# A change to a kernel

A Trainium2 kernel in Tile. Each change is traced through the code before it is run; then its result is given, and at the end why.

## The inputs

From the reference program:

~~~python
D_MODEL = 1024
BATCH = 1
SEQ = 128
DEPTH = 2
DEC_BATCH = 1
DEC_SEQ = 512
PAST_LEN = 128
GRID_W = 64
N_MIXERS = 2
N_POOL_LAYERS = (DEPTH + 1) // 2
N_RET_LAYERS = DEPTH // 2
POOL_WINDOWS = (2, 4, 8, 16)
POOL_GROUPS = 4
POOL_GC = D_MODEL // POOL_GROUPS
RET_HEADS = 4
RET_DK = D_MODEL // RET_HEADS
RET_DV = 2 * RET_DK
RET_HK = RET_HEADS * RET_DK
RET_HV = RET_HEADS * RET_DV
RET_IN = 2 * RET_HK + 2 * RET_HV
RET_CHUNK = 128
D_FF = 4 * D_MODEL
ROPE_BASE = 10000.0
NORM_EPS = 1e-6
GN_EPS = 1e-5
N_MOD = 6
kernel_name = "hybrid_pool_retention_diffusion_step"
_drawn_inputs = setup_inputs
def setup_inputs(seed: int = 0) -> dict:
    key = jax.random.key(seed)
    ks = jax.random.split(key, 20)
    f32 = jnp.float32
    nrm = lambda k, s: jax.random.normal(k, s, f32)
    return {
        "x_prompt": nrm(ks[0], (BATCH, SEQ, D_MODEL)),
        "x_sample": nrm(ks[1], (DEC_BATCH, DEC_SEQ, D_MODEL)),
        "state_ret": 0.5 * nrm(ks[2], (DEC_BATCH, N_RET_LAYERS, 2, RET_HEADS, RET_DK, RET_DV)),
        "c": nrm(ks[3], (DEC_BATCH, D_MODEL)),
        "c_ctx": nrm(ks[4], (D_MODEL,)),
        "w_ada": 0.5 * D_MODEL ** -0.5 * nrm(ks[5], (DEPTH, D_MODEL, N_MOD * D_MODEL)),
        "b_ada": 0.01 * nrm(ks[6], (DEPTH, N_MOD * D_MODEL)),
        "norm_mix_w": 1.0 + 0.05 * nrm(ks[7], (DEPTH, D_MODEL)),
        "norm_mlp_w": 1.0 + 0.05 * nrm(ks[8], (DEPTH, D_MODEL)),
        "pool_w": POOL_GC ** -0.5 * nrm(ks[9], (N_POOL_LAYERS, POOL_GROUPS, POOL_GC, POOL_GC)),
        "pool_b": 0.01 * nrm(ks[10], (N_POOL_LAYERS, POOL_GROUPS, POOL_GC)),
        "pool_scale": 1.0 + 0.1 * nrm(ks[11], (N_POOL_LAYERS, D_MODEL)),
        "ret_w_in": D_MODEL ** -0.5 * nrm(ks[12], (N_RET_LAYERS, D_MODEL, RET_IN)),
        "ret_decay": 5.0 + jnp.arange(RET_HEADS, dtype=f32)[None, None, :]
                     + 0.1 * nrm(ks[13], (N_RET_LAYERS, 2, RET_HEADS)),
        "ret_gn_w": 1.0 + 0.05 * nrm(ks[14], (N_RET_LAYERS, RET_HEADS, RET_DV)),
        "ret_w_out": RET_HV ** -0.5 * nrm(ks[15], (N_RET_LAYERS, RET_HV, D_MODEL)),
        "mlp_w1": D_MODEL ** -0.5 * nrm(ks[16], (DEPTH, D_MODEL, D_FF)),
        "mlp_w2": D_FF ** -0.5 * nrm(ks[17], (DEPTH, D_FF, D_MODEL)),
        "final_norm_w": 1.0 + 0.05 * nrm(ks[18], (D_MODEL,)),
    }
def setup_inputs(seed=0):
    import zlib
    import numpy as np
    out = dict(_drawn_inputs(seed))
    spreads = {}
    factors = {'pool_b': 6.821, 'ret_gn_w': 6.481}
    for name, (base, spread) in spreads.items():
        noise = np.random.default_rng([zlib.crc32(name.encode()), seed]).standard_normal(out[name].shape)
        drawn = base * np.exp(spread * noise) if base else spread * noise
        out[name] = __import__('jax').numpy.asarray(drawn.astype(out[name].dtype))
    for name, factor in factors.items():
        out[name] = (out[name] * factor).astype(out[name].dtype)
    return out
~~~

## The kernel

This version passes the check below. Parts that the changes do not touch are left out, as marked.

~~~python
from contextlib import ExitStack
import numpy as np
import concourse.bass as bass
import concourse.tile as tile
from concourse import mybir
from concourse._compat import with_exitstack
F32 = mybir.dt.float32
F32R = mybir.dt.float32r
I16 = mybir.dt.int16
I32 = mybir.dt.int32
AF = mybir.ActivationFunctionType
ALU = mybir.AluOpType
AX = mybir.AxisListType
PSUM = bass.MemoryType.PSUM
D = 1024
KD = D // 128
SEQ = 128
LAT = 512
GRID_W = 64
ROWS = LAT // GRID_W
DFF = 4096
HEADS = 4
DK = 256
DV = 512
# ... lines 25 to 27 left out
TOK = LAT + SEQ
HALF = TOK // 2
HALVES = (slice(0, HALF), slice(HALF, TOK))
PARTS = (((0, slice(0, HALF)),), ((0, slice(0, LAT - HALF)), (1, slice(LAT - HALF, HALF))))
C_ID = 0
C_ROPE = 128
C_N = C_ROPE + 4 * (ROWS + GRID_W)
# ... lines 35 to 40 left out
PLAN = ("a2 l a4 v a5 a5 w0 a2 w1 a2 w2 a2 w3 a2 w4 a2 w5 a2 w6 a2 w7",
        "a1", "a1", "a1", "a1", "a1", "a1", "a1", "a1")
LAG = 1
FIRST = "x x x x x"
LATE = (False, True)
TURN = 5
BACK = 5
OTHER = (0, 0)
# ... lines 49 to 54 stand in the diff
         ((), ()))
def constants():
    half, quarter = DK // 2, DK // 4
    freqs = np.float32(10000.0) ** (-np.arange(quarter, dtype=np.float32) / np.float32(quarter))
    freqs = freqs.astype(np.float32)
    tab = np.zeros((128, C_N), np.float32)
    tab[:, C_ID:C_ID + 128] = np.eye(128, dtype=np.float32)
    col = C_ROPE
    for scale in (1.0, DK ** -0.5):
        for n in (ROWS, GRID_W):
            ang = np.arange(n, dtype=np.float32)[None, :] * freqs[:, None]
            c, s = np.cos(ang), np.sin(ang)
            tab[:, col:col + n] = np.concatenate([c, c], 0) * scale
            tab[:, col + n:col + 2 * n] = np.concatenate([-s, s], 0) * scale
            col += 2 * n
# ... lines 70 to 74 left out
    inv = np.zeros((4, TOK), np.float32)
    for g, w in enumerate(WINDOWS):
# ... lines 77 to 85 left out
    return tab, win, inv
@with_exitstack
def hybrid_kernel(ctx: ExitStack, tc: tile.TileContext, x_prompt, x_sample, state_ret, c, c_ctx, w_ada, b_ada,
                  norm_mix_w, norm_mlp_w, pool_w, pool_b, pool_scale, ret_w_in, ret_decay, ret_gn_w, ret_w_out,
                  mlp_w1, mlp_w2, final_norm_w, tab, win, inv, y_prompt, y_sample, new_state):
    nc = tc.nc
    V, S, G, T = nc.vector, nc.scalar, nc.gpsimd, nc.tensor
    uid = [0]
    def nm(s):
        uid[0] += 1
        return f"{s}_{uid[0]}"
    const = ctx.enter_context(tc.tile_pool(name="const", bufs=1))
    xp = ctx.enter_context(tc.tile_pool(name="xp", bufs=1))
    hp = ctx.enter_context(tc.tile_pool(name="hp", bufs=1))
# ... lines 100 to 112 stand in the diff
        return hi, lo
    def rsqrt(y, v, t):
        V.tensor_scalar(y.bitcast(I32), v.bitcast(I32), 1, None, ALU.logical_shift_right)
        V.tensor_scalar(y.bitcast(I32), y.bitcast(I32), -1.0, float(0x5f3759df), ALU.mult, ALU.add)
        V.tensor_tensor(t, y, y, ALU.mult)
        V.tensor_tensor(t, t, v, ALU.mult)
        V.scalar_tensor_tensor(t, t, -10.0 / 3.0, t, ALU.add, ALU.mult)
# ... lines 120 to 124 left out
    def load(src, shape, st=None):
        if not st:
            pool, n = extra[0] if extra else (wst, 2)
            if extra:
                extra.append(extra.pop(0))
            st = pool.tile([128, 2048], F32, tag="wst", name=nm("wst"), bufs=n)
        st = st.rearrange("p (a b) -> p a b", a=shape[0])
        nc.sync.dma_start(out=st, in_=src.rearrange("(k p) n -> p k n", p=128))
        return st
    def split_w(src, sub=V, pool=wsp):
        k, n = src.shape[1:]
        if pool is wsp:
            hi, lo = (pool.tile([128, 1024], F32R, tag=e, name=nm(e), bufs=4) for e in ("whi", "wlo"))
        else:
            both = pool.tile([128, 2048], F32, tag="both", name=nm("both"), bufs=4).bitcast(F32R)
            hi, lo = both[:, 0:1024], both[:, 1024:2048]
        hi, lo = (z.rearrange("p (k n) -> p k n", k=k) for z in (hi, lo))
        return split(src, hi, lo, sub)
    def weights(src, pools=(wsp,), other=0):
        k = src.shape[0] // 128
        wide = 1024 // k
        raw, parts = {}, {}
        def get(j):
            i = j * 128 // wide
            if i not in parts:
                if i // 2 not in raw:
                    raw[i // 2] = load(src[:, i // 2 * 2 * wide:(i // 2 + 1) * 2 * wide], (k, 2 * wide))
                parts[i] = split_w(raw[i // 2][:, :, i % 2 * wide:(i % 2 + 1) * wide], sub=G if i < other else V,
                                   pool=pools[i % len(pools)])
            o = j * 128 % wide
            return [z[:, :, o:o + 128] for z in parts[i]]
        return get
    def mm3(out, w, a, first, last, more=False):
        (wh, wl), (ah, al) = w, a
        T.matmul(out, wh, ah, start=first, stop=False, skip_group_check=more)
        T.matmul(out, wh, al, start=False, stop=False, skip_group_check=more)
        T.matmul(out, wl, ah, start=False, stop=last, skip_group_check=more)
    def gemm(ws, act, h, mid=None):
        out = [bank()[:, 0:HALF] for _ in ws]
        for k in range(len(act)):
# ... lines 165 to 171 stand in the diff
    fp0 = first.__enter__()
    rc = fp0.tile([16, 128], F32, name="rc")
    nc.scalar.dma_start(out=rc[0:8], in_=c.rearrange("a (n p) -> (a n) p", p=128))
    nc.gpsimd.dma_start(out=rc[8:16], in_=c_ctx.rearrange("(n p) -> n p", p=128))
    tab_sb = const.tile([128, C_N], F32, name="tab_sb")
    nc.scalar.dma_start(out=tab_sb[:, 0:C_ROPE], in_=tab[:, 0:C_ROPE])
# ... lines 178 to 185 stand in the diff
    S.activation(cs, pc[:, 0:16].rearrange("p (c k) -> p k c", c=2), AF.Silu)
    c4 = const.tile([128, KD, 4], F32, name="c4")
    V.memset(c4, 0.0)
    V.tensor_copy(c4[:, :, 0:2], cs)
    chl = const.tile([128, KD, 4], F32R, name="chl")
    V.tensor_copy(chl[:, :, 0:2], cs)
    V.tensor_tensor(chl[:, :, 2:4], cs, chl[:, :, 0:2].bitcast(F32), ALU.subtract)
    vec = const.tile([128, 168], F32, name="vec")
    O_MIX, O_MLP, O_PB, O_PS, O_FN, O_GN, O_B = 0, 16, 32, 40, 48, 56, 72
    def vectors():
        r0 = fp0.tile([72, 128], F32, name="r0")
        r1 = fp0.tile([96, 128], F32, name="r1")
        for o, src in ((O_MIX, norm_mix_w), (O_MLP, norm_mlp_w), (O_PB, pool_b), (O_PS, pool_scale),
                       (O_FN, final_norm_w), (O_GN, ret_gn_w)):
            names = " ".join("abc"[:len(src.shape)])
            flat = src.rearrange(f"{names} -> ({names})") if len(src.shape) > 1 else src
            n = flat.shape[0] // 128
            nc.scalar.dma_start(out=r0[o:o + n, :], in_=flat.rearrange("(n p) -> n p", p=128))
        nc.scalar.dma_start(out=r1, in_=b_ada.rearrange("l (n p) -> (l n) p", p=128))
        pv = bank()
        T.transpose(pv[:, 0:72], r0, ident[0:72, 0:72])
        T.transpose(pv[:, 72:168], r1, ident[0:96, 0:96])
        V.tensor_copy(vec, pv[:, 0:168])
    mod = [[const.tile([128, KD, 2], F32, name=f"mod{i}_{m}") for m in range(6)] for i in range(2)]
    ready = set()
    room = [None, None]
    def ada(works, lag):
# ... lines 213 to 237 left out
        def sums(acc, w, kk):
# ... lines 239 to 253 left out
        def issue():
            place, args = queue.pop(0)
# ... lines 256 to 260 left out
        def load_all():
            for i, m, _ in works:
                for q in range(2):
                    for p in range(0, 4, 2):
                        col = m * D + q * 512
                        yield load(w_ada[i, p * 256:p * 256 + 512, col:col + 512], (4, 512), room[0] and room[0]())
        half, loads, pieces = set(), [], load_all()
# ... lines 268 to 299 left out
    def ada_sums(works, place):
        for i, m in works:
            for q in range(4):
                col = m * D + q * 256
                w = load(w_ada[i, :, col:col + 256], (8, 256))
                acc = place()
                for k in range(KD):
# ... lines 307 to 313 left out
                pt = bank()
                for j in range(2):
                    for k in range(2):
                        T.transpose(pt[:, (2 * j + k) * 128:(2 * j + k + 1) * 128], acc[j][:, k * 128:(k + 1) * 128], ident)
                V.tensor_reduce(mod[i][m][:, q * 2:q * 2 + 2, :], pt.rearrange("p (j n k) -> p n j k", j=2, n=2),
                                axis=AX.X, op=ALU.add)
            ob = O_B + i * 48 + m * KD
            V.tensor_tensor(mod[i][m], mod[i][m], vec[:, ob:ob + KD].unsqueeze(2).to_broadcast([128, KD, 2]), ALU.add)
            ready.add((i, m))
    def stepper(gen):
        def step(n=1, until=None):
            while n if until is None else until not in ready:
                try:
                    next(gen)
                except StopIteration:
                    return
                n -= 1
        return step
    def scale_of(i, m, o):
        a = const.tile([128, KD, 2], F32, name=nm("a"))
# ... lines 334 to 340 stand in the diff
            self.acc, self.ones, self.n, self.eps = None, ones, 0, eps
            self.late = [] if late else None
            self.v = self.r = None
        def add(self, *ts):
            first = self.n == 0
            sq = tmp.tile([128, HALF], F32, tag="sqacc", name=nm("sqacc"), bufs=2) if first else th()
            o = 0
            for t in ts:
                S.activation(sq[:, o:o + t.shape[-1]], t, AF.Square)
                o += t.shape[-1]
            if self.late is not None:
                if first:
                    V.tensor_scalar(sq, sq, self.eps, None, ALU.add)
                self.late.append(sq)
                self.total(BACK)
            elif first:
                self.acc = sq
            elif self.n == 1:
                V.scalar_tensor_tensor(self.acc, sq, self.eps, self.acc, ALU.add, ALU.add)
            else:
                V.tensor_tensor(self.acc, self.acc, sq, ALU.add)
            self.n += 1
        def total(self, left):
            while len(self.late) > left:
                start = self.v is None
                if start:
                    self.v = bank()[:, 0:HALF]
                T.matmul(self.v, self.ones, self.late.pop(0), start=start, stop=left == 0 and not self.late)
        def rstd(self):
# ... lines 370 to 377 left out
            y = tmp.tile([128, HALF], F32, tag="rstd", name=nm("rstd"), bufs=2)
# ... lines 379 to 382 left out
        return [hp.tile([128, TOK], dt, tag=f"h{d}{e}", name=nm(f"h{d}{e}")) for e in "hl"]
# ... lines 384 to 393 left out
        for j, cols in PARTS[h]:
# ... lines 395 to 403 left out
        for j, cols in PARTS[h]:
            x = xT[d][:, HALVES[h]][:, cols]
            V.scalar_tensor_tensor(x, ps[:, cols], gate[:, d, j:j + 1], x, ALU.mult, ALU.add)
    def tail(product, gate, along):
        sqs = [Squares(ones_d, NORM_EPS * D / 128) for _ in range(2)]
        for h in range(2):
            for n in range(KD):
                ps = product(n, h)
                if h == 1:
                    along(n, sqs[0])
                add_to_x(n, h, ps, gate)
                sqs[h].add(xT[n][:, HALVES[h]])
        along(KD, sqs[0])
        return sqs[1]
    def normed(norm):
        r, splits = [], []
        def along(n, sq):
            if n == 0:
                r.append(sq.rstd())
                return
            splits.append(norm(0, n - 1, r[0]))
            for part in splits[:-1] if n < KD else splits:
                part()
            del splits[:-1]
        return along
    def follow(sq, norm, items):
# ... lines 430 to 432 left out
        out = products(items[0], 0, lambda: r.append(sq.rstd()))
        splits = []
        for d in range(KD):
            splits.append(norm(1, d, r[0]))
            if d:
                splits[d - 1]()
        splits[-1]()
        items[0][2](0, out)
        for h in range(2):
# ... lines 442 to 447 stand in the diff
        astep = stepper(ada([(0, m, modes) for m, modes in zip((1, 0, 2, 4, 3), MODES)], LAG))
        ss = pp.tile([128, 8], F32, name="ss")
        rs = pp.tile([128, 8], F32, name="rs")
        r2 = pp.tile([128, 8], F32, name="r2")
        xt = []
        for word in FIRST.split():
            if word[0] == "a":
                astep(int(word[1:]))
            else:
                i = len(xt)
                xt.append(pp.tile([128, D], F32, name=f"xt{i}"))
                nc.sync.dma_start(out=xt[i], in_=toks[i])
        for i in range(5):
            junk = wsp.tile([128, D], F32R, tag="whi", name=nm("junk"))
            S.activation(junk, xt[i], AF.Square, accum_out=ss[:, i:i + 1])
        def turned(i, copy):
            for b in range(2):
                ps = bank()
                for d in range(4):
                    o = (b * 4 + d) * 128
                    T.transpose(ps[:, d * 128:(d + 1) * 128], xt[i][:, o:o + 128], ident)
                copy(xall[:, b * 4:b * 4 + 4, i * 128:i * 128 + 128], ps.rearrange("p (d t) -> p d t", d=4))
# ... lines 470 to 473 left out
        for i in range(3, 5):
            turned(i, S.copy)
# ... lines 476 to 493 left out
        def pooled(d):
            if not a0:
                astep(until=(0, 0))
                a0.append(scale_of(0, 1, O_MIX))
# ... lines 498 to 501 left out
            cols = slice(d * 128, (d + 1) * 128)
            sub = slice(d % 2 * 128, d % 2 * 128 + 128)
            ps, pq, pr = bank(), bank(), bank()
            for i in range(4):
                T.transpose(ps[:, i * 128:(i + 1) * 128], xt[i][:, cols], ident)
            T.transpose(pq[:, 0:128], xt[4][:, cols], ident)
            for i in range(4):
# ... lines 509 to 512 left out
                for e, z in enumerate((xh, xl)):
                    T.matmul(pr[:, lo * GRID_W:hi * GRID_W], z[i // 2][:, i % 2, sub], pm[:, o + lo:o + hi, :],
                             start=(i == 0 and e == 0), stop=(i == 3 and e == 1))
            T.matmul(pq[:, 128:256], xt[4][:, cols], win_sb[:, g * SEQ:(g + 1) * SEQ], start=True, stop=True)
            n_ = hp.tile([128, TOK], F32, tag=f"h{d}h", name=nm("n"))
            t = pp.tile([128, TOK], F32, tag="df", name=nm("df"), bufs=2)
            for j, cols, z, mean in ((0, slice(0, LAT), ps, pr), (1, slice(LAT, TOK), pq[:, 0:128], pq[:, 128:256])):
                sc_, sh_ = a0[0][:, d, j:j + 1], mod[0][0][:, d, j:j + 1]
                S.activation(n_[:, cols], z, AF.Identity, scale=sc_, bias=sh_)
                V.scalar_tensor_tensor(t[:, cols], mean, sc_, iv[:, cols], ALU.mult, ALU.mult)
                V.scalar_tensor_tensor(t[:, cols], t[:, cols], sh_, n_[:, cols], ALU.add, ALU.subtract)
            diff.append(split(t, *h_tiles(d)))
        def load_tables():
            nc.sync.dma_start(out=win_sb, in_=win)
            nc.sync.dma_start(out=tab_sb[:, C_ROPE:], in_=tab[:, C_ROPE:])
        def run(plan):
            for word in plan.split():
                {"w": pooled, "a": astep, "v": vectors, "l": load_tables}[word[0]](*([int(word[1:])] if word[1:] else []))
        run(PLAN[0])
        astep(until=(0, 2))
        ga = pp.tile([128, KD, 2], F32, name="ga0")
        gb = pp.tile([128, KD, 2], F32, name="gb0")
        V.tensor_tensor(ga, mod[0][2], vec[:, O_PS:O_PS + KD].unsqueeze(2).to_broadcast([128, KD, 2]), ALU.mult)
        V.tensor_tensor(gb, ga, vec[:, O_PB:O_PB + KD].unsqueeze(2).to_broadcast([128, KD, 2]), ALU.mult)
        for d in range(KD):
            for j, cols in ((0, slice(0, LAT)), (1, slice(LAT, TOK))):
                S.activation(xT[d][:, cols], xT[d][:, cols], AF.Identity, bias=gb[:, d, j:j + 1])
        pw = []
        pst = wst.tile([128, 2048], F32, tag="wst", name=nm("wst")).rearrange("p (g k n) -> p g k n", g=4, k=2)
        nc.sync.dma_start(out=pst, in_=pool_w[0].rearrange("g (k p) n -> p g k n", p=128))
        for g in range(0, 4, 2):
            hi, lo = (wsp.tile([128, 1024], F32R, tag=e, name=nm(e)).rearrange("p (g k n) -> p g k n", g=2, k=2)
                      for e in ("whi", "wlo"))
            split(pst[:, g:g + 2], hi, lo)
            pw.append((hi, lo))
# ... lines 548 to 553 left out
        for h in range(2):
            for n in range(KD):
# ... lines 556 to 567 left out
        for d in range(1, KD):
            splits.append(norm0(0, d, r0))
# ... lines 570 to 574 left out
    tables = []
    def decays():
        dec = th()[:, 0:8]
        y, s, s2, lg, ll, nlg = (const.tile([128, 8], F32, name=f"lg{k}") for k in range(6))
        nc.sync.dma_start(out=dec, in_=ret_decay.rearrange("a b c -> a (b c)").to_broadcast([128, 8]))
        S.activation(y, dec, AF.Exp, scale=-float(np.log(2.0)))
# ... lines 581 to 584 left out
        V.tensor_scalar(lg, s2, 1.0 / 19.0, 1.0 / 17.0, ALU.mult, ALU.add)
        for q in (15, 13, 11, 9, 7, 5, 3, 1):
            V.tensor_tensor(lg, lg, s2, ALU.mult)
            V.tensor_scalar(lg, lg, 1.0 / q, None, ALU.add)
        V.scalar_tensor_tensor(lg, lg, -2.0, s, ALU.mult, ALU.mult)
        yield
        S.activation(ll, y, AF.Ln, scale=-1.0, bias=1.0)
        V.tensor_tensor(ll, ll, lg, ALU.subtract)
        V.tensor_scalar(s, y, 0.5, None, ALU.is_gt)
        V.tensor_tensor(ll, ll, s, ALU.mult)
# ... lines 595 to 605 stand in the diff
        for rr in range(2):
# ... lines 607 to 630 stand in the diff
                    for f, (d, h) in ((b12, (q, 1)), (b22, (q + 4, 1)), (b11, (q, 0)), (b21, (q + 4, 0))):
                        hi, lo = (z.bitcast(F32) for z in part(d, h))
                        V.tensor_tensor(f, hi, lo, ALU.add)
                    V.tensor_tensor(b22, b12, b22, ALU.subtract)
                    split(b22, *place(q, 1))
                    V.tensor_tensor(b12, b11, b12, ALU.subtract)
                    split(b12, *part(q, 1))
                    V.tensor_tensor(b11, b22, b11, ALU.subtract)
                    split(b11, *place(q, 0))
                    V.tensor_tensor(b21, b11, b21, ALU.add)
                    split(b21, *place(q, 2))
                return ([[part(q + o, h) for q in range(4)] for o, h in ((0, 0), (4, 0))] +
                        [[place(q, t) for q in range(4)] for t in range(2)] +
                        [[part(q + o, h) for q in range(4)] for o, h in ((0, 1), (4, 1))] +
                        [[place(q, 2) for q in range(4)]])
            def seven(src):
                (a11, a12), (a21, a22) = ([st[:, 4 * e:4 * e + 4] for e in range(2)] for st in (
                    load(src[:, o:o + 256], (8, 256)) for o in (0, 256)))
                def parts():
                    return [wsp.tile([128, 1024], dt, tag=e, name=nm(e), bufs=4).rearrange("p (k n) -> p k n", k=4)
                            for e, dt in (("whi", F32R), ("wlo", F32R))]
                yield split(a11, *parts())
                yield split(a12, *parts())
                V.tensor_tensor(a21, a21, a22, ALU.add)
                V.tensor_tensor(a11, a11, a21, ALU.add)
                yield split(a11, *parts())
                V.tensor_tensor(a12, a12, a11, ALU.add)
                V.tensor_tensor(a11, a11, a22, ALU.subtract)
                yield split(a11, *parts())
# ... lines 660 to 668 stand in the diff
                    after = next(ws, None)
                    for t in range(2):
                        fresh = (name, t) not in banks
                        if fresh:
                            banks[name, t] = bank()[:, 0:HALF]
                        ps = banks[name, t]
                        for k in range(4):
                            mm3(ps, [z[:, k, t * 128:t * 128 + 128] for z in w], ops[p][k], fresh and k == 0, k == 3, not fresh)
                        n = half * 4 + t
                        if p in (0, 2, 3):
                            kept[p, t] = th()
                            S.copy(kept[p, t], ps)
                        elif p == 1:
                            V.tensor_tensor(kept[0, t], kept[0, t], ps, ALU.add)
                            take(n, 0, kept[0, t])
                        elif p == 4:
                            V.tensor_tensor(kept[3, t], kept[3, t], ps, ALU.subtract)
                            take(n + 2, 1, kept[3, t])
                        elif p == 5:
                            take(n, 1, ps)
                        else:
# ... lines 690 to 702 stand in the diff
                            hidden(n + j, h, ps)
# ... lines 704 to 718 stand in the diff
                            room[0] = room[1]
                        for h in range(2):
                            hidden(n, h, gemm([get(2 * b, n)], hm, h)[0])
                        step(STEPS[b][0][n])
                if i == 0 and b == 0:
# ... lines 724 to 730 stand in the diff
                    step(STEPS[b][1][n])
    def modulations():
        yield from ada([(0, 5, MODE5)], 0)
        yield from ada_sums([(1, 1), (1, 0)], lambda: [tmp.tile([128, HALF], F32, tag="sqacc", name=nm("acc"),
                                                                bufs=2)[:, 0:256] for _ in range(2)])
    step0 = stepper(modulations())
    h1 = []
    def norm1(h, d, r):
        if not h1:
            step0(until=(1, 0))
            h1.extend([scale_of(1, 1, O_MIX + KD), mod[1][0], [h_tiles(d) for d in range(KD)]])
        return norm_tile(h, d, r, *h1)
# ... lines 743 to 751 stand in the diff
            rot, prm = {}, {}
            gets = {}
            for nmq, c0 in (("q", hd * DK), ("k", 1024 + hd * DK)):
                gets[nmq] = weights(ret_w_in[0, :, c0:c0 + 256])
                for t in range(2):
                    parts = slots(4 * (nmq == "k") + 2 * t, LAT)
                    t1 = rp.tile([128, LAT], F32, tag=f"q{t}", name=nm("q")) if nmq == "q" else None
                    prm[nmq, t] = rp.tile([128, SEQ], F32, tag=f"p{nmq}{t}", name=nm("pr"))
                    rot[nmq, t] = (t1, parts)
            def take(nmq, t, h, ps):
                ct = C_ROPE if nmq == "q" else C_ROPE + 144
                t1, parts = rot[nmq, t]
                n = (HALF, LAT - HALF)[h]
                cols = slice(HALF * h, HALF * h + n)
                sw = th()[:, 0:n]
                t1 = th()[:, 0:n] if t1 is None else t1[:, cols]
                S.copy(sw[0:64], ps[64:128, 0:n])
                S.copy(sw[64:128], ps[0:64, 0:n])
                if h == 1:
                    S.activation(prm[nmq, t], ps[:, n:HALF], AF.Copy, scale=1.0 if nmq == "q" else DK ** -0.5)
                rw = slice(HALF // GRID_W * h, HALF // GRID_W * h + n // GRID_W)
                shape = [128, n // GRID_W, GRID_W]
                if t == 0:
                    cb, sb = (tab_sb[:, ct + o:ct + o + 8][:, rw].unsqueeze(2).to_broadcast(shape) for o in (0, 8))
                else:
                    cb, sb = (tab_sb[:, ct + o:ct + o + 64].unsqueeze(1).to_broadcast(shape) for o in (16, 80))
                grid = lambda z: z.rearrange("p (r q) -> p r q", q=GRID_W)
                V.tensor_tensor(grid(t1), grid(ps[:, 0:n]), cb, ALU.mult)
                V.tensor_tensor(grid(sw), grid(sw), sb, ALU.mult)
                V.tensor_tensor(t1, t1, sw, ALU.add)
                split(t1, *[z[:, cols] for z in parts])
            def pair(nmq):
                def take2(h, out):
                    for t, ps in enumerate(out):
                        take(nmq, t, h, ps)
                return [lambda t=t: gets[nmq](t) for t in range(2)], h1t, take2
            def single(nmq, t):
                for h in range(2):
                    take(nmq, t, h, gemm([gets[nmq](t)], h1t, h)[0])
            return (rot, prm), [pair("q"), pair("k")], [(lambda u=u: single(*u)) for u in
                                                         ((nmq, t) for nmq in "qk" for t in range(2))]
        def mean_of(src):
            m = rp.tile([128, 1], F32, tag="cm", name=nm("cm"), bufs=4)
            V.tensor_reduce(m, src, axis=AX.X, op=ALU.add)
            V.tensor_scalar(m, m, -1.0 / DV, None, ALU.mult)
            return m
        def centre(src, hi, lo):
            m = mean_of(src)
            S.activation(hi, src, AF.Identity, bias=m)
            V.scalar_tensor_tensor(lo, src, m, hi.bitcast(F32), ALU.add, ALU.subtract)
            return hi, lo
        def values(hd):
            out = [bank() for _ in range(5)]
            c0 = 2048 + hd * DV
# ... lines 806 to 823 left out
        def states(hd, prm, vpr):
# ... lines 825 to 828 left out
            for rr in range(2):
                both = t5().bitcast(F32R)
# ... lines 831 to 844 left out
        def gates(hd):
            get = weights(ret_w_in[0, :, 4096 + hd * DV:4096 + (hd + 1) * DV])
# ... lines 847 to 875 left out
        def attend(hd, rot, prm, vs, vpc, dm, state_operands, first):
            osl = [bank() for _ in range(4)]
            def from_state(r, t):
                sh_, sl_, q = first if r == t == 0 else state_operands(r, t)
                for e in range(4):
                    cols = slice(e * 128, (e + 1) * 128)
# ... lines 882 to 892 left out
            def outputs(jt, sc_):
                for e in range(4):
                    cols = slice(e * 128, (e + 1) * 128)
# ... lines 896 to 932 left out
        qk, pairs, _ = queries_keys(0)
# ... lines 934 to 943 left out
        for hd in range(HEADS):
            gate = gates(hd)
# ... lines 946 to 956 left out
            get = weights(ret_w_out[0, hd * DV:(hd + 1) * DV])
            if hd < HEADS - 1:
# ... lines 959 to 963 left out
                qk, _, singles = queries_keys(hd + 1)
# ... lines 965 to 968 left out
    def finish():
# ... lines 970 to 976 left out
        def rstd(h, sq):
# ... lines 978 to 983 left out
        def out(h, j):
            o = starts[h][j]
            for b in range(2):
                ps = bank()
                for d in range(4):
                    T.transpose(ps[:, d * 128:(d + 1) * 128], xT[b * 4 + d][:, o:o + 128], ident)
                y = hp.tile([128, TOK], F32, tag=f"h{1 + 3 * h + j}{'hl'[b]}", name=nm("y"))[:, 0:512]
# ... lines 991 to 1008 left out
def kernel(**inputs):
# ... lines 1010 to 1013 left out
    tab, win, inv = constants()
    given = [(name, inputs[name]) for name in _INS] + [("tab", tab), ("win", win), ("inv", inv)]
    for name, a in given:
        a = np.ascontiguousarray(a)
        arrays[f"in_{name}_dram"] = a
        args.append(nc.dram_tensor(f"in_{name}_dram", a.shape, mybir.dt.from_np(a.dtype), kind="ExternalInput").ap())
    for i, (shape, dtype) in enumerate(_OUTS):
        dt = mybir.dt.from_np(np.dtype(dtype))
        args.append(nc.dram_tensor(f"out_{i}_dram", shape, dt, kind="ExternalOutput").ap())
# ... lines 1023 to 1026 left out
~~~

## The check

Each version is built for the chip and then run in the instruction-level simulator with its race detector on. The run must end, and the outputs must be finite and agree with the reference within bounds. A version can fail by a data race, a semaphore race, a deadlock, NaN or inf, wrong values, a read of memory that it has not written, or a refusal by the build. The simulator fills memory that was never written with NaN and refuses most reads of bytes that still belong to an earlier tile. Tile gives a tile its slot at its first write; tiles of one tag take their slots in the order in which the code first writes them, while other ready work may be reordered; a deadlock over slots is found when the kernel is built. The race detector takes semaphore waits and drains, with what follows from them, as order. Queue order serves between TensorE's matmuls and transposes, except in the row-tile case below; on another engine it does not order a compute instruction's write after an earlier compute instruction's read, whatever the distance. It also counts as data races, when nothing orders them, two engines on one PSUM bank and 32-partition quadrant, reads included; two matmuls from different row tiles of one tiling mode into one bank and quadrant; and two Pool instructions in which different Q7 cores both read or both write the same 16 partitions, the cores being counted from each operand's start partition. A wait on an engine's compute instruction covers its earlier compute instructions. Most reads of SBUF or PSUM bytes last written under another tensor's name are refused, padding included.

## Change 1, to the kernel above

~~~diff
--- before.py
+++ after.py
@@ -49,6 +49,8 @@
 AHEAD = 1
 FREE = 5
 FAST = ((1, 2, 3), (1, 2, 3))
+BOTH = ((), (0, 1, 2))
+PART = (False, True)
 STEPS = (((0, 0, 0, 0, 3, 2, 3, 0), (0, 1, 0, 1, 0, 0, 0, 0)),
          ((), (0, 1, 0, 1, 0, 1, 0, 0)),
          ((), (0, 1, 0, 1, 0, 1, 0, 0)),
@@ -100,13 +102,15 @@
     wst = ctx.enter_context(tc.tile_pool(name="wst", bufs=2))
     wsp = ctx.enter_context(tc.tile_pool(name="wsp", bufs=4))
     tmp = ctx.enter_context(tc.tile_pool(name="tmp", bufs=1))
+    dram = ctx.enter_context(tc.tile_pool(name="dram", bufs=1, space=bass.MemoryType.DRAM))
     psum = ctx.enter_context(tc.tile_pool(name="psum", bufs=8, space=PSUM))
     def bank():
         return psum.tile([128, 512], F32, tag="ps", name=nm("ps"))
+    stage = [None, 512]
     def th():
         return t5()[:, 0:HALF]
     def t5():
-        return tmp.tile([128, 512], F32, tag="t", name=nm("t"), bufs=7)
+        return stage[0].tile([128, stage[1]], F32, tag="t", name=nm("t"), bufs=7)
     def split(src, hi, lo, sub=V):
         S.copy(hi, src)
         sub.tensor_tensor(lo, src, hi.bitcast(F32), ALU.subtract)
@@ -165,7 +169,7 @@
             if mid and k == len(act) // 2:
                 mid()
             for o, w in zip(out, ws):
-                mm3(o, [z[:, k] for z in w], [z[:, HALVES[h]] for z in act[k]], k == 0, k == len(act) - 1)
+                mm3(o, [z[:, k] for z in w], [z[h] if isinstance(z, list) else z[:, HALVES[h]] for z in act[k]], k == 0, k == len(act) - 1)
         return out
     toks = [x_sample[0, 128 * i:128 * i + 128, :] for i in range(4)] + [x_prompt[0]]
     first = tc.tile_pool(name="first", bufs=1)
@@ -178,8 +182,6 @@
     ident = tab_sb[:, C_ID:C_ID + 128]
     ones_d = const.tile([128, 128], F32, name="ones_d")
     V.memset(ones_d, 1.0 / D)
-    ones_v = const.tile([128, 128], F32, name="ones_v")
-    V.memset(ones_v, 1.0 / DV)
     pc = bank()
     T.transpose(pc[:, 0:16], rc, ident[0:16, 0:16])
     cs = fp0.tile([128, KD, 2], F32, name="cs")
@@ -334,7 +336,7 @@
         V.scalar_tensor_tensor(a, mod[i][m], 1.0, vec[:, o:o + KD].unsqueeze(2).to_broadcast([128, KD, 2]),
                                ALU.add, ALU.mult)
         return a
-    xall = xp.tile([128, KD, TOK], F32, name="xall")
+    xall = xp.tile([128, KD, TOK], F32, tag="xall", name="xall")
     xT = [xall[:, d, :] for d in range(KD)]
     class Squares:
         def __init__(self, ones, eps, late=False):
@@ -442,6 +444,7 @@
             for item in items[1 - h:]:
                 item[2](h, products(item, h))
     with tc.tile_pool(name="pool", bufs=1) as pp:
+        stage[:] = [pp, 512]
         extra[:] = [(wst, 2), (pp, 3), (pp, 3), (wst, 2), (pp, 3)]
         win_sb = pp.tile([128, W_N], F32, name="win_sb")
         room[1] = lambda: pp.tile([128, 1024], F32, tag="acc", name=nm("acc"), bufs=1)
@@ -595,11 +598,6 @@
         V.tensor_tensor(lg, lg, ll, ALU.add)
         V.tensor_scalar(nlg, lg, -1.0, None, ALU.mult)
         zeta = const.tile([128, 8], F32, name="zeta")
-        npos = const.tile([128, 896], I16, name="npos")
-        G.iota(npos, [[1, 896]], base=-384, channel_multiplier=-1)
-        ipos = const.tile([128, 2, 512], I16, name="ipos")
-        G.iota(ipos[:, 0, :], [[1, 512]], base=1, channel_multiplier=0)
-        G.iota(ipos[:, 1, :], [[-1, 512]], base=512, channel_multiplier=0)
         ppos = const.tile([128, 2], F32, name="ppos")
         G.iota(ppos[:, 0:1], [[1, 1]], base=127, channel_multiplier=-1, allow_small_or_imprecise_dtypes=True)
         G.iota(ppos[:, 1:2], [[1, 1]], base=0, channel_multiplier=1, allow_small_or_imprecise_dtypes=True)
@@ -607,24 +605,31 @@
             V.tensor_scalar(zeta[:, 4 * rr:4 * rr + 4], lg[:, 4 * rr:4 * rr + 4], ppos[:, rr:rr + 1], None, ALU.mult)
         yield
         S.activation(zeta, zeta, AF.Exp)
-        tables.extend((lg, nlg, npos, ipos, zeta))
+        tables.extend((lg, nlg, zeta))
     logs = decays()
     def mlp(i, sq, norm, hm, step, along):
         with tc.tile_pool(name=f"hid{i}", bufs=1) as hid:
+            stage[:] = [hid, HALF]
             room[:] = [None, lambda: hid.tile([128, 2048], F32, tag="both", name=nm("both"), bufs=4)]
             blocks = [slice(b * 1024, (b + 1) * 1024) for b in range(4)]
             gets = []
             for cols in blocks:
                 gets.append(weights(mlp_w1[i, :, cols], other=OTHER[i] if cols is blocks[0] else 0))
-                gets.append(weights(mlp_w2[i, cols], (wsp, hid) if cols is blocks[3] else (wsp,)))
+                gets.append(weights(mlp_w2[i, cols], (wsp, hid) if cols is blocks[3] and not BOTH[i] else (wsp,)))
             def get(b, n):
                 for o in range(1, AHEAD + 1):
-                    if b * 8 + n + o < 64 and not ((b * 8 + n + o) // 16 in FAST[i] and (b * 8 + n + o) // 8 % 2 == 0):
-                        gets[(b * 8 + n + o) // 8]((n + o) % 8)
+                    at = b * 8 + n + o
+                    if at < 64 and at // 16 not in (FAST, BOTH)[at // 8 % 2][i] and not (PART[i] and 4 <= at < 8):
+                        gets[at // 8](at % 8)
                 return gets[b](n)
             def quarters():
-                both = [hid.tile([128, 2048], F32, tag="both", name=nm("tq"), bufs=4).bitcast(F32R) for _ in range(4)]
-                place = lambda q, t: [both[q][:, (2 * t + e) * HALF:(2 * t + e + 1) * HALF] for e in range(2)]
+                if BOTH[i]:
+                    places = {(q, t): [hid.tile([128, HALF], F32R, tag=f"T{q}{t}{e}", name=nm("tq")) for e in "hl"]
+                              for q in range(4) for t in range(3)}
+                    place = lambda q, t: places[q, t]
+                else:
+                    both = [hid.tile([128, 2048], F32, tag="both", name=nm("tq"), bufs=4).bitcast(F32R) for _ in range(4)]
+                    place = lambda q, t: [both[q][:, (2 * t + e) * HALF:(2 * t + e + 1) * HALF] for e in range(2)]
                 part = lambda d, h: [z[:, HALVES[h]] for z in hm[d]]
                 for q in range(4):
                     b11, b12, b21, b22 = (th() for _ in range(4))
@@ -660,9 +665,8 @@
                 yield split(a21, *parts())
                 yield split(a12, *parts())
                 yield split(a22, *parts())
-            def fast(b, half, ops, take):
-                col = b * 1024 + half * 512
-                ws = seven(mlp_w1[i, :, col:col + 512])
+            def fast(src, half, ops, take):
+                ws = seven(src[:, half * 512:(half + 1) * 512])
                 banks, kept = {}, {}
                 w = next(ws)
                 for p, name in enumerate(("u", "c11", "u", "c21", "u", "u", "c21")):
@@ -690,13 +694,100 @@
                             V.tensor_tensor(kept[2, t], ps, kept[2, t], ALU.subtract)
                             take(n + 2, 0, kept[2, t])
                     w = after
+            def fast_to_x(src, half, ops):
+                ws = seven(src[:, half * 512:(half + 1) * 512])
+                banks = {}
+                def put(n, h, ps, gate):
+                    t = th()
+                    for j, cols in PARTS[h]:
+                        S.activation(t[:, cols], ps[:, cols], AF.Copy, scale=gate[:, n, j:j + 1])
+                    nc.gpsimd.dma_start(out=away[n][h], in_=t, accum_op=ALU.add)
+                w = next(ws)
+                for p, name in enumerate(("u", "c11", "u", "c21", "u", "u", "c21")):
+                    after = next(ws, None)
+                    for t in range(2):
+                        fresh = (name, t) not in banks
+                        if fresh:
+                            banks[name, t] = bank()[:, 0:HALF]
+                        ps = banks[name, t]
+                        for k in range(4):
+                            mm3(ps, [z[:, k, t * 128:t * 128 + 128] for z in w], ops[p][k], fresh and k == 0, k == 3, not fresh)
+                        n = half * 4 + t
+                        put(*((n, 0), (n, 0), (n + 2, 0), (n + 2, 1), (n + 2, 1), (n, 1), (n + 2, 0))[p], ps,
+                            minus if p in (2, 4) else mod[i][5])
+                    w = after
+            if BOTH[i]:
+                away = [[dram.tile([128, HALF], F32, name=nm("away")) for _ in range(2)] for _ in range(KD)]
+                minus = const.tile([128, KD, 2], F32, name="minus")
+                V.tensor_scalar(minus, mod[i][5], -1.0, None, ALU.mult)
+            def hidden_quarters():
+                a = [[[hid.tile([128, HALF], F32R, tag=f"a{n}{h}{e}", name=nm("a")) for e in "hl"] for h in range(2)]
+                     for n in range(8)]
+                sums = {}
+                def places():
+                    if not spare:
+                        spare.append(xp.tile([128, 16, HALF], F32R, tag="xall", name="spare"))
+                    for at, (q, t) in enumerate((q, t) for q in range(4) for t in range(3)):
+                        sums[q, t] = [spare[0][:, 2 * at + e] for e in range(2)] if at < 8 else [
+                            hid.tile([128, HALF], F32R, tag=f"s{q}{t}{e}", name=nm("s")) for e in "hl"]
+                    return ([[a[q + o][h] for q in range(4)] for o, h in ((0, 0), (4, 0))] +
+                            [[sums[q, t] for q in range(4)] for t in range(2)] +
+                            [[a[q + o][h] for q in range(4)] for o, h in ((0, 1), (4, 1))] +
+                            [[sums[q, 2] for q in range(4)]])
+                kept, have = {}, set()
+                full = lambda z: z.bitcast(F32)
+                def less(out, z, parts, op=ALU.subtract):
+                    for part in parts:
+                        V.tensor_tensor(out, z, full(part), op)
+                        z = out
+                def take(n, h, ps):
+                    q, r = n % 4, th()
+                    S.activation(r, ps, AF.Relu)
+                    if n < 4 and h == 1:
+                        f = kept[q] = tmp.tile([128, HALF], F32, tag=("sqacc", "rstd")[q // 2], name=nm("kept"), bufs=2)
+                    else:
+                        f = th()
+                    S.activation(f, r, AF.Square)
+                    if not (n < 4 and h == 1):
+                        split(f, *a[n][h])
+                    have.add((n, h))
+                    if n < 4 and (q, 0) in have and (q, 1) in have:
+                        t = th()
+                        if h == 0:
+                            V.tensor_tensor(t, f, kept[q], ALU.subtract)
+                        else:
+                            less(t, f, a[q][0])
+                            V.tensor_scalar(t, t, -1.0, None, ALU.mult)
+                        split(t, *a[q][1])
+                    elif n >= 4:
+                        t = th()
+                        if h == 1:
+                            V.tensor_tensor(t, kept[q], f, ALU.subtract)
+                            split(t, *sums[q, 1])
+                            less(t, t, a[q][0])
+                            split(t, *sums[q, 0])
+                            if (n, 0) in have:
+                                less(t, t, a[n][0], ALU.add)
+                                split(t, *sums[q, 2])
+                        elif (n, 1) in have:
+                            less(t, f, sums[q, 0], ALU.add)
+                            split(t, *sums[q, 2])
+                return take, places
+            spare = []
             for b in range(4):
-                act = [[hid.tile([128, TOK], F32R, tag=f"a{n}{e}", name=nm("a")) for e in "hl"] for n in range(8)]
-                def hidden(n, h, ps):
-                    r, f = th(), th()
-                    S.activation(r, ps, AF.Relu)
-                    S.activation(f, r, AF.Square)
-                    split(f, *[z[:, HALVES[h]] for z in act[n]])
+                if b in BOTH[i]:
+                    hidden, places2 = hidden_quarters()
+                else:
+                    act = [[[hid.tile([128, HALF], F32R, tag=f"a{n}{h}{e}", name=nm("a")) for h in range(2)] for e in "hl"]
+                           for n in range(8)] if BOTH[i] else [
+                        [[z[:, HALVES[h]] for h in range(2)] for z in (hid.tile([128, TOK], F32R, tag=f"a{n}{e}",
+                                                                                name=nm("a")) for e in "hl")]
+                        for n in range(8)]
+                    def hidden(n, h, ps):
+                        r, f = th(), th()
+                        S.activation(r, ps, AF.Relu)
+                        S.activation(f, r, AF.Square)
+                        split(f, *[z[h] for z in act[n]])
                 def pair(n):
                     def take(h, out):
                         for j, ps in enumerate(out):
@@ -704,15 +795,22 @@
                     return [lambda j=j: get(0, n + j) for j in range(2)], hm, take
                 if b == 0:
                     follow(sq, norm, [pair(0), pair(2)])
-                if b in FAST[i]:
-                    if b == FAST[i][0]:
+                    if BOTH[i]:
+                        for n in range(KD):
+                            for h in range(2):
+                                nc.sync.dma_start(out=away[n][h], in_=xT[n][:, HALVES[h]])
+                if b in BOTH[i]:
+                    ops2 = places2()
+                if b in FAST[i] or b == 0 and PART[i]:
+                    if b == (0 if PART[i] else FAST[i][0]):
                         ops = quarters()
-                    for half in range(2):
-                        fast(b, half, ops, hidden)
+                    for half in range(b == 0, 2):
+                        fast(mlp_w1[i, :, blocks[b]], half, ops, hidden)
                         if i == 0 and b == 3:
                             next(logs, None)
                             next(logs, None)
-                    get(2 * b + 1, 0)
+                    if b not in BOTH[i]:
+                        get(2 * b + 1, 0)
                 else:
                     for n in range(4 if b == 0 else 0, 8):
                         if n == FREE:
@@ -724,7 +822,17 @@
                     step(until=(0, 5))
                 if b == 3:
                     room[:] = [None, None]
+                    if BOTH[i]:
+                        back = xp.tile([128, KD, TOK], F32, tag="xall", name="back")
+                        xT[:] = [back[:, d, :] for d in range(KD)]
+                        for n in range(KD):
+                            for h in range(2):
+                                nc.sync.dma_start(out=xT[n][:, HALVES[h]], in_=away[n][h])
                     return tail(lambda n, h: gemm([get(7, n)], act, h)[0], mod[i][5], along)
+                if b in BOTH[i]:
+                    for half in range(2):
+                        fast_to_x(mlp_w2[i, blocks[b]], half, ops2)
+                    continue
                 for n in range(KD):
                     for h in range(2):
                         add_to_x(n, h, gemm([get(2 * b + 1, n)], act, h)[0], mod[i][5])
@@ -743,9 +851,17 @@
     sq = mlp(0, sq, norm0, h0[2], step0, normed(norm1))
     h1t = h1[2]
     with tc.tile_pool(name="ret", bufs=1) as rp:
+        stage[:] = [rp, 512]
         def r5():
             return rp.tile([128, 512], F32R, tag="r5", name=nm("r5"), bufs=6)
-        lg, nlg, npos, ipos, zeta = tables
+        lg, nlg, zeta = tables
+        npos = rp.tile([128, 896], I16, name="npos")
+        G.iota(npos, [[1, 896]], base=-384, channel_multiplier=-1)
+        ipos = rp.tile([128, 2, 512], I16, name="ipos")
+        G.iota(ipos[:, 0, :], [[1, 512]], base=1, channel_multiplier=0)
+        G.iota(ipos[:, 1, :], [[-1, 512]], base=512, channel_multiplier=0)
+        ones_v = rp.tile([128, 128], F32, name="ones_v")
+        V.memset(ones_v, 1.0 / DV)
         def slots(n, width):
             return [rp.tile([128, TOK], F32R, tag=f"A{n + e}", name=nm("A"))[:, 0:width] for e in range(2)]
         def queries_keys(hd):
~~~

### Trace

1. The hunks, in order.
   - Constants: `BOTH`, `PART`. Layer 1 gets the second product fast in blocks 0 to 2, and the second half of block 0's first product fast too.
   - A DRAM pool `dram`. `stage` moves tag `t` (7 slots) from `tmp` to the pool of the current phase.
   - `gemm` accepts lists of halves. `ones_v` leaves `const`. `xall` gets a tag.
   - `npos` and `ipos` leave `const` for `rp`; `tables` has three entries.
   - `mlp`: `get`, `quarters` (tags `T..`), `fast(src, ...)`, new `fast_to_x`, `away`, `minus`, `hidden_quarters`, `spare`, `back`.
   - `ret`: `npos`, `ipos`, `ones_v` are made there.

2. Space. Old layer 1: `both` 4*8192 = 32768, `a` 16*2560 = 40960, `t` 7*2048 = 14336, const parts 1792+2048+512 = 4352; total 92416 bytes. New layer 1: `T` 24*1280 = 30720, `a` 32*1280 = 40960, `s` 8*1280 = 10240, `t` 7*1280 = 8960, `minus` 64; total 90944. `both` is not written in layer 1: the weights go to `hid` only under `not BOTH[i]`, and the `room` path stands in the slow branch. Layer 0 has 82752 against 92416. The pool phase does not grow, and the ret phase grows by only the 64 bytes of `minus`. Closed.

3. `xall` tag: `spare` is 16*320*4 = 20480 bytes, and `xall` is 8*640*4 = 20480. Can `spare` overwrite x too early? `follow`, which reads x for `norm(1, d, ...)`, comes first in block 0. The copies to `away` come next, then `places2()`. `spare` is first written by a `take` with n >= 4, which `follow` (n 0 to 3) never reaches. The slot is released only after those reads. `back` is first written at b = 3, after the last read of `spare` in block 2. `xT[:] = ...` changes the list in place, so `tail` and `finish` see `back`.

4. `away`: 16 tiles with distinct names. Each is first written by `nc.sync.dma_start(out=away[n][h], in_=xT...)` and then takes accumulating DMAs on gpsimd. The Trainium skill puts accumulation during a DMA on SWDGE only, which is the engine used, and warns that two accumulates in flight on the same bytes lose one. Are they ordered? They are successive writes of one tracked tile, so each waits on the previous one; `back` reads after the last. The source `t` is fp32 like the destination, so there is no cast.

5. Signs in `fast_to_x`. Old `fast`: (n,0) = u0 + c11; (n+2,1) = c21 at p3 minus u at p4; (n,1) = u at p5; (n+2,0) = c21 at p6 minus u at p2. New targets by p: (n,0), (n,0), (n+2,0), (n+2,1), (n+2,1), (n,1), (n+2,0), with `minus` at p 2 and 4. They agree. The largest n+2 is 4+1+2 = 7. Six banks are used, as in `fast`, of which four need be live at once. The Activation reads of PSUM between accumulation steps are synchronised reads, which the Trainium skill allows; later steps carry no start flag, so the bits stay set.

6. `hidden_quarters`, block 1, half 0. p1 gives (0,0),(1,0): split to `a[q][0]`. p4 gives (2,1),(3,1): kept under tag `rstd`. p5 gives (0,1),(1,1): kept under `sqacc`, then t = -(b12 - b11) goes to `a[q][1]`. p6 gives (2,0),(3,0): t = b11 - b12.
   Half 1: p1 splits (4,0). p4, n = 6: b12 - b22 goes to `sums[2,1]`, minus b11 to `sums[2,0]`; (6,0) is absent. p5, n = 4: also plus `a[4][0]` into `sums[0,2]`. p6, n = 6: f + `sums[2,0]` into `sums[2,2]`. This equals `quarters`, and the operand order matches. Block 0 reaches (n,0) before (n,1) for n below 4, then half 1 as above.

7. Slots of `t`. At p4 in half 1, `kept[2]` and `kept[3]` hold four, and r, f, t make seven of seven. r and f are freed by their readers without any tile beyond these seven, so no cycle forms. `sqacc` and `rstd` have two slots each: `kept` 0 and 1 use the first, 2 and 3 the second, and all are read by half 1 of the same block. Layer 1 never enters the slow branch, so no stepper takes those tags in between.

8. `get`: for layer 1, n = 3 gives at = 4, skipped by `PART`. At b = 3, `get(7, 0)` asks for 57; 57//16 = 3 is not in `BOTH[1]`, so it is fetched. For layer 0, odd entries test an empty tuple, as before. `range(b == 0, 2)` starts at 1 only for block 0, and layer 0 does not reach it there. The lists of `act` index as [n][e][h] in both branches, which is what `gemm` and the slow `hidden` read.

9. `minus` reads `mod[1][5]` before block 0. Who writes it is in the omitted retention lines. The old code read it at the first `add_to_x` of the layer with no printed wait for (1, 5), so an earlier writer is consistent with what is printed.

10. `t` across pool ends. Late squares (`BACK = 5`) keep up to five `th()` tiles, now in `pp`, and `follow` calls `sq.rstd()` inside `mlp`, after `pp` closes. Are they drained earlier? Lines 570 to 574 are left out and could hold a `total(0)`. Likewise `finish` must take the second half's reciprocal root after `mlp(1, ...)` has closed `hid`; whether its scratch comes from `th()` is in lines 978 to 983, left out. Both are open questions; neither closes on printed lines, and neither is shown to fail.

11. `ret`: `npos`, `ipos` and `ones_v` are written right after `stage[:] = [rp, 512]`, before any use there, by the same instructions as before. `decays` takes `th()` in its first part, during `mlp(0)`. `AF.Copy` with a per-partition scale operand: the Trainium skill says scale may be a per-partition pointer whatever the table, so it is legal.

12. Weighing: the arithmetic, slots, space and ordering of the printed lines hold. The riskiest new access is the reuse of x's slot by `spare`, closed by the copies to `away` standing before `places2()`. The residual risk is step 10, scratch tiles outliving their pool; a fault of that kind would likely show at the build. The forecast is a pass, with modest confidence.

Verdict before the run: it passes the check (chance of passing: 57 in 100).

### Result

The version deadlocked.

~~~text
DeadlockException: Deadlock detected!
Tile whi_2771_16278 (needed by I-16280, InstTensorCopy from kernel.py::115) is waiting for a slot of tag 'whi' of pool 'wsp' (bufs=4); all of that tag's slots are held by whi_2755_16155, whi_2757_16159, whi_2762_16210, whi_2766_16243.
If the tiles on a line above must be live at the same time, raise bufs= for their tag or give some of them another tag.
  line 1139, in kernel: with tile.TileContext(nc) as tc:
~~~

## Why change 1 failed

Another version passed the same check. Against the failing version (the hunks that bear on the fault; 7 others are left out):

~~~diff
--- before.py
+++ after.py
@@ -615,7 +613,7 @@
             gets = []
             for cols in blocks:
                 gets.append(weights(mlp_w1[i, :, cols], other=OTHER[i] if cols is blocks[0] else 0))
-                gets.append(weights(mlp_w2[i, cols], (wsp, hid) if cols is blocks[3] and not BOTH[i] else (wsp,)))
+                gets.append(weights(mlp_w2[i, cols], (wsp, hid) if cols is blocks[3] else (wsp,)))
             def get(b, n):
                 for o in range(1, AHEAD + 1):
                     at = b * 8 + n + o
@@ -623,13 +621,8 @@
                         gets[at // 8](at % 8)
                 return gets[b](n)
             def quarters():
-                if BOTH[i]:
-                    places = {(q, t): [hid.tile([128, HALF], F32R, tag=f"T{q}{t}{e}", name=nm("tq")) for e in "hl"]
-                              for q in range(4) for t in range(3)}
-                    place = lambda q, t: places[q, t]
-                else:
-                    both = [hid.tile([128, 2048], F32, tag="both", name=nm("tq"), bufs=4).bitcast(F32R) for _ in range(4)]
-                    place = lambda q, t: [both[q][:, (2 * t + e) * HALF:(2 * t + e + 1) * HALF] for e in range(2)]
+                both = [hid.tile([128, 2048], F32, tag="both", name=nm("tq"), bufs=4).bitcast(F32R) for _ in range(4)]
+                place = lambda q, t: [both[q][:, (2 * t + e) * HALF:(2 * t + e + 1) * HALF] for e in range(2)]
                 part = lambda d, h: [z[:, HALVES[h]] for z in hm[d]]
                 for q in range(4):
                     b11, b12, b21, b22 = (th() for _ in range(4))
~~~

The request that fails is in the last product of layer 1, block 3. `tail` runs `for h in range(2):` outside `for n in range(KD):`, so every weight part of `mlp_w2` read at h = 0 is read again at h = 1, and `weights` caches it in `parts`. Here k = 8 and wide = 128, so there are eight parts. `(wsp, hid) if cols is blocks[3] and not BOTH[i] else (wsp,)` is `(wsp,)` in layer 1, so all eight need tag `whi`, with `bufs=4`.

The uids fit. `get(2 * b + 1, 0)` makes parts 1 and 0 (whi_2755, whi_2757). `tail` then takes ps, sqacc, wst, whi_2762, wlo, ps, t, whi_2766, wlo, ps, t, wst, whi_2771: parts 2, 3 and 4. Part 4 waits for a release that needs h = 1, whose banks of tag `ps` the code first writes only after those of n = 4 to 7 at h = 0, and these need part 4 and the later ones.

The rule is in the message: all slots are held by tiles that must be live together. The repair's `(wsp, hid) if cols is blocks[3]` puts alternate parts in `both`, four and four. That cures it. Making `quarters` share `both` likely only pays for the space. The earlier kernel had the same `tail` and was protected by `(wsp, hid)`.

On a chip. The build stops while the instructions are being ordered, so no program exists and nothing reaches a chip.

The trace in hindsight. Step 2 passed over the fault. It noted, correctly, "the weights go to `hid` only under `not BOTH[i]`" and booked this as saved space, without asking why block 3 had used two pools. Step 8 found that 57 is fetched but never counted how long each part lives. `tail`'s loop order, `parts` in `weights` and `bufs=4` in `split_w` are all printed: eight live parts against four slots, while `(wsp, hid)` gave four plus four.

Step 12's "slots ... hold" is therefore false. Step 7 counted only `t`, `sqacc` and `rstd`.

Step 10 raised scratch tiles outliving their pool. The message does not report that, and with seven hunks of the passing version left out, the printed lines do not settle whether it was a fault.

Step 2's sum of 90944 is right for the code as written, which never writes `both` in layer 1; the repair needs those 32768 bytes again, and its printed hunks drop the `T` tiles (30720).

To carry over. When a change narrows the pools that a cached weight getter draws from, count the parts that stay live across the consumer's outer loop against the slots left, rather than booking the dropped pool as saved space.
